# A change to a kernel

A Trainium2 kernel in raw Bass. Each change is traced through the code before it is run; then its result is given, and at the end why.

## The inputs

From the reference program:

~~~python
D_MODEL = 1024
BATCH = 1
SEQ = 1024
DEPTH = 2
DEC_BATCH = 8
DEC_SEQ = 4
PAST_LEN = 2048
PAGE_SIZE = 128
N_A = DEPTH // 2
N_B = DEPTH - N_A
POOL_WINDOWS = (2, 4, 8, 16)
N_POOL_GROUPS = len(POOL_WINDOWS)
W_A = 2 * D_MODEL
GW = W_A // N_POOL_GROUPS
POOL_BUF = max(POOL_WINDOWS) - 1
HEAD_DIM = 64
N_HEADS = D_MODEL // HEAD_DIM
W_B = N_HEADS * HEAD_DIM
Q_BLOCK = 128
EPS = 1e-6
NEG = -1e30
F_BIAS_CENTER = 3.0
kernel_name = 'yoco_pool_forgetting_attention_step'
_drawn_inputs = setup_inputs
def setup_inputs(seed: int = 0) -> dict:
    key = jax.random.key(seed)
    ks = jax.random.split(key, 24)
    f32 = jnp.float32
    n_pages = PAST_LEN // PAGE_SIZE
    n_used = DEC_BATCH * n_pages
    n_phys = n_used + n_used // 4
    nrm = lambda k, s, sc: jax.random.normal(k, s, f32) * sc
    page_table = jax.random.permutation(ks[0], n_phys)[:n_used].reshape(DEC_BATCH, n_pages).astype(jnp.int32)
    kv_w = jnp.concatenate([
        nrm(ks[1], (D_MODEL, 2 * W_B), D_MODEL ** -0.5),
        nrm(ks[2], (D_MODEL, N_HEADS), 0.1 * D_MODEL ** -0.5)], axis=1)
    return {
        'x_prompt': nrm(ks[3], (BATCH, SEQ, D_MODEL), 1.0),
        'x_sample': nrm(ks[4], (DEC_BATCH, DEC_SEQ, D_MODEL), 1.0),
        'state_pool': nrm(ks[5], (N_A, DEC_BATCH, POOL_BUF, W_A), 1.0),
        'cache_k': nrm(ks[6], (n_phys, PAGE_SIZE, N_HEADS, HEAD_DIM), 1.0),
        'cache_v': nrm(ks[7], (n_phys, PAGE_SIZE, N_HEADS, HEAD_DIM), 1.0),
        'cache_logf': jax.nn.log_sigmoid(F_BIAS_CENTER + nrm(ks[8], (n_phys, PAGE_SIZE, N_HEADS), 0.5)),
        'page_table': page_table,
        'c_prompt': nrm(ks[9], (BATCH, D_MODEL), 1.0),
        'c_sample': nrm(ks[10], (DEC_BATCH, D_MODEL), 1.0),
        'ada_w': nrm(ks[11], (DEPTH, D_MODEL, 3 * D_MODEL), 0.5 * D_MODEL ** -0.5),
        'ada_b': nrm(ks[12], (DEPTH, 3 * D_MODEL), 0.02),
        'pre_g': 1.0 + nrm(ks[13], (DEPTH, D_MODEL), 0.05),
        'post_g': 1.0 + nrm(ks[14], (DEPTH, D_MODEL), 0.05),
        'a_in_w': nrm(ks[15], (N_A, D_MODEL, 2 * W_A), D_MODEL ** -0.5),
        'a_grp_w': nrm(ks[16], (N_A, N_POOL_GROUPS, GW, GW), GW ** -0.5),
        'a_scale': 1.0 + nrm(ks[17], (N_A, W_A), 0.1),
        'a_out_w': nrm(ks[18], (N_A, W_A, D_MODEL), W_A ** -0.5),
        'kv_g': 1.0 + nrm(ks[19], (D_MODEL,), 0.05),
        'kv_w': kv_w,
        'f_b': F_BIAS_CENTER + nrm(ks[20], (N_HEADS,), 0.5),
        'b_in_w': nrm(ks[21], (N_B, D_MODEL, 2 * W_B), D_MODEL ** -0.5),
        'b_out_w': nrm(ks[22], (N_B, W_B, D_MODEL), W_B ** -0.5),
    }
def setup_inputs(seed=0):
    import zlib
    import numpy as np
    out = dict(_drawn_inputs(seed))
    spreads = {}
    factors = {'cache_logf': 3.233, 'post_g': 2.787}
    for name, (base, spread) in spreads.items():
        noise = np.random.default_rng([zlib.crc32(name.encode()), seed]).standard_normal(out[name].shape)
        drawn = base * np.exp(spread * noise) if base else spread * noise
        out[name] = __import__('jax').numpy.asarray(drawn.astype(out[name].dtype))
    for name, factor in factors.items():
        out[name] = (out[name] * factor).astype(out[name].dtype)
    return out
~~~

## The kernel

This version passes the check below. Parts that the changes do not touch are left out, as marked.

~~~python
from contextlib import ExitStack
import concourse.bass as bass
from concourse import mybir
ALU = mybir.AluOpType
ACT = mybir.ActivationFunctionType
AX_X = mybir.AxisListType.X
F32 = mybir.dt.float32
F32R = mybir.dt.float32r
I32 = mybir.dt.int32
P = 128
D = 1024
KD = D // P
SEQ = 1024
QB = SEQ // P
NB = 8
NT = 4
NS = NB * NT
T = SEQ + NS
TT = QB + 1
# ... lines 20 to 22 left out
KA = W_A // P
# ... lines 24 to 29 left out
NCOND = 1 + NB
NH = 16
HD = 64
NP = NH // 2
PAGE = 128
NPG = 16
PAST = NPG * PAGE
NR = NH * NT
EPS = 1e-6
NEG = -1e30
BANK = 512
RAW = 2
SPL = 2
# ... lines 43 to 45 left out
QUAD = 32
TOKEN_GROUPS = ((0, 1, 2), (3, 4, 5), (6, 7, 8))
def rows_of(i):
    return P if i < QB else NS
# ... lines 50 to 64 left out
    dve.tensor_tensor(w["lo"][:, 0, 0:kt, :], w["raw"][:, 0, 0:kt, :], w["hi"][:, 0, 0:kt, :].bitcast(F32),
                      ALU.subtract).then_inc(w["split"], 1)
# ... lines 67 to 72 left out
        raw, hi, lo = (w[n][:, j % r, 0:kt, :] for n, r in (("raw", RAW), ("hi", SPL), ("lo", SPL)))
# ... lines 74 to 82 left out
        raw, high, low = (w[n][:, j % r, 0:kt, :] for n, r in (("raw", RAW), ("hi", SPL), ("lo", SPL)))
# ... lines 84 to 89 left out
def product(pe, w, j, kt, acc, act_hi, act_lo, k0, first=True, last=True, moving_ready=None):
    pe.wait_ge(w["split"], j + 1)
    hi, lo = w["hi"], w["lo"]
# ... lines 93 to 95 left out
        for s, (wt, act) in enumerate(((hi, act_hi), (hi, act_lo), (lo, act_hi))):
# ... lines 97 to 104 left out
def build(nc, x_prompt, x_sample, state_pool, cache_k, cache_v, cache_logf, page_table, c_prompt,
# ... lines 106 to 113 left out
    class Arena:
        def __init__(self, at):
            self.at = at
        def take(self, name, shape, dt=F32):
            n = size[dt]
            for d in shape[1:]:
                n *= d
            t = nc.alloc_sbuf_tensor_at(name, shape, dt, offset=self.at)
            self.at = (self.at + n + 31) // 32 * 32
            assert self.at <= top, (name, self.at - top)
            return t
    stage_sems = []
    def sem(name):
        stage_sems.append(nc.alloc_semaphore(name))
        return stage_sems[-1]
# ... lines 129 to 131 left out
    s_xout = [nc.alloc_semaphore(f"s_xout{i}") for i in range(2)]
# ... lines 133 to 138 left out
    gate_d = scratch("gate_d", (2, NCOND, D))
    g_d = scratch("g_d", (KA, P, T))
    x1_d = scratch("x1_d", (TT, P, D))
# ... lines 142 to 144 left out
    og_d = scratch("og_d", (NP, P, T))
# ... lines 146 to 149 left out
    yp = y_prompt.rearrange("a (t p) d -> p (a t) d", p=P)
    ys = y_sample.rearrange("b t d -> (b t) d")
# ... lines 152 to 160 left out
    ident = keep.take("ident", [P, P])
# ... lines 162 to 169 left out
    act_at = keep.at
    actH = keep.take("actH", [P, KA, T], F32R)
    actL_at = keep.at
    actL = keep.take("actL", [P, KA, T], F32R)
    free = keep.at
# ... lines 175 to 178 left out
    ps = ctx.enter_context(nc.psum_tensor("ps", [P, 8, BANK], F32))
# ... lines 180 to 190 left out
    def chainer(name):
        s, n = sem(name), [0]
        def link(eng, ins):
            n[0] += 1
            ins.then_inc(s, 1)
            eng.wait_ge(s, n[0])
        return link
    def b_t(ap):
        return ap[:, :, 1:NCOND].unsqueeze(3).broadcast_to([P, KD, NB, NT])
    class NormedTranspose:
# ... lines 201 to 218 left out
        def pe(self, pe, x_tok, x_ready, x_count, lo=0, hi=None):
            nt, hi = len(self.targets), len(self.rounds) if hi is None else hi
# ... lines 221 to 247 left out
        def pool(self, pool, lo=0, hi=None):
# ... lines 249 to 251 left out
        def dve(self, dve, link, lo=0, hi=None):
            tmp, hi = self.tmp, len(self.rounds) if hi is None else hi
# ... lines 254 to 276 left out
            for k0, A, B in self.targets:
                hi, lo = (x[:, k0:k0 + KD, SEQ:T] for x in (actH, actL))
                v = t.rearrange("p (k b t) -> p k b t", k=KD, b=NB)
                s4 = src.rearrange("p (k b t) -> p k b t", k=KD, b=NB)
                for k in range(KD):
                    if B is not None:
                        bc = A[:, k, 1:NCOND].unsqueeze(2).broadcast_to([P, NB, NT])
                        ins = dve.tensor_tensor(v[:, k], s4[:, k], bc, ALU.mult)
# ... lines 285 to 287 left out
                if B is not None:
                    for k in range(KD):
                        bc = B[:, k, 1:NCOND].unsqueeze(2).broadcast_to([P, NB, NT])
                        ins = dve.tensor_tensor(v[:, k], v[:, k], bc, ALU.add)
# ... lines 292 to 295 left out
    def stage_entry():
# ... lines 297 to 310 left out
        ss = a.take("ss1", [P, TT])
        rstd = a.take("rstd1", [P, TT])
        SLOT = T * 4
# ... lines 314 to 320 left out
        junk = Arena(actL_at + (KD + 2) * SLOT).take("junk1", [P, D])
# ... lines 322 to 350 left out
        s_x = [sem(f"s_x{i}") for i in range(3)]
# ... lines 352 to 355 left out
        s_ss_init, s_ss, s_var, s_std, s_xn = (sem(n) for n in ("s_ss_init", "s_ss", "s_var", "s_std", "s_xn"))
# ... lines 357 to 360 left out
        s_sz, s_g = sem("s_sz"), sem("s_g")
        s_gout = [sem(f"s_gout{i}") for i in range(2)]
        link, plink = chainer("dve_chain1"), chainer("pool_chain1")
# ... lines 364 to 368 left out
        with nc.Block() as block:
            @block.sync
            def _(sp):
# ... lines 372 to 410 left out
            def _(pool):
                pool.memset(ident[:, :], 0.0).then_inc(s_id, 1)
                pool.wait_ge(s_id, 1)
                pool.affine_select(out=ident[:, :], in_=ident[:, :], compare_op=ALU.not_equal, fill=1.0,
                                   base=0, pattern=[[-1, P]], channel_multiplier=1).then_inc(s_const, 1)
                pool.memset(scT[:, :, :], 0.0).then_inc(s_const, 1)
                for t in range(HIST):
                    pool.memset(inv[:, t:t + 1], 1.0 / (t + 1)).then_inc(s_inv, 1)
                split_range(pool, w, jobs, 0, 2)
                normed.pool(pool)
                pool.wait_ge(normed.turned, len(normed.rounds) + 1)
                for i in range(2):
                    pool.memset(U[:, i, 0:HIST], 0.0).then_inc(s_pad, 1)
                    pool.memset(win[:, i, :], 0.0).then_inc(s_pad, 1)
                split_range(pool, w, jobs, 2, len(jobs))
            @block.tensor
            def _(pe):
# ... lines 428 to 515 left out
            def _(act):
# ... lines 517 to 524 left out
                for q, tiles in enumerate(X3):
                    act.wait_ge(s_x[q], 32 if q == 2 else 16)
                    for i in tiles:
# ... lines 528 to 530 left out
                        act.activation(junk[0:r, :], x_tok[0:r, i, :], ACT.Square,
                                       accum_out=ss[0:r, i:i + 1]).then_inc(s_ss, 1)
# ... lines 533 to 592 left out
            def _(dve):
                def add_bias(n):
                    r = n * (KD + 1) + KD
                    row = ada[r % 3][:, 0:BANK]
# ... lines 597 to 599 left out
                def modulation(n, l):
# ... lines 601 to 605 left out
                    for q in range(2):
                        k = slice(4 * q, 4 * q + 4)
                        ins = dve.scalar_tensor_tensor(
# ... lines 609 to 635 left out
                for n, (kind, gr, i) in enumerate(kinds):
                    j = gr * GT + i
                    u = U[:, j % 2]
                    if kind == "u":
# ... lines 640 to 647 left out
                        while step < size_w:
                            lo = 2 * step - 1
# ... lines 650 to 707 left out
    class GroupTranspose:
# ... lines 709 to 776 left out
        def dve_sample(self, dve, link):
# ... lines 778 to 785 left out
            for k0, A, B in self.targets:
                hi, lo = (x[:, k0:k0 + KD, SEQ:T] for x in (actH, actL))
                for k in range(KD):
                    if B is not None:
                        bc = A[:, k, 1:NCOND].unsqueeze(2).broadcast_to([P, NB, NT])
                        ins = dve.tensor_tensor(v[:, k], s4[:, k], bc, ALU.mult)
# ... lines 792 to 794 left out
                if B is not None:
                    for k in range(KD):
                        bc = B[:, k, 1:NCOND].unsqueeze(2).broadcast_to([P, NB, NT])
                        ins = dve.tensor_tensor(v[:, k], v[:, k], bc, ALU.add)
# ... lines 799 to 801 left out
    def stage_token_out(layer, mat, nk, load, x_src, targets):
# ... lines 803 to 805 left out
        mov = Arena(a.at).take(f"mov_{tag}", [P, 4, T])
        y = a.take(f"y_{tag}", [P, 3, D])
        x_in = a.take(f"x_in_{tag}", [P, 3, D])
        G = a.take(f"G_{tag}", [P, 2, D])
        postg_at = a.at
        postg = a.take(f"postg_{tag}", [P, D])
        junk = Arena(postg_at).take(f"junk_{tag}", [P, D])
        tmp = a.take(f"tmp_{tag}", [P, 4, 3 * P])
        ss = a.take(f"ss_{tag}", [P, 2, TT])
        rstd = a.take(f"rstd_{tag}", [P, 2, TT])
        jobs = [mat[k * P:(k + 1) * P, :].rearrange("p (a n) -> p a n", a=KD) for g in TOKEN_GROUPS for k in range(nk)]
        s_in = [sem(f"s_in_{tag}{i}") for i in range(4)]
        s_high, s_low = sem(f"s_high_{tag}"), sem(f"s_low_{tag}")
        s_g, s_gs, s_G, s_init = (sem(f"{n}_{tag}") for n in ("s_gin", "s_gsin", "s_G", "s_init"))
        s_x = [sem(f"s_x{i}_{tag}") for i in range(3)]
        s_y, s_ya, s_yd = (sem(f"{n}_{tag}") for n in ("s_y", "s_ya", "s_yd"))
        s_ss, s_ss2, s_var, s_std = (sem(f"{n}_{tag}") for n in ("s_ss", "s_ss2", "s_var", "s_std"))
        s_scaled, s_new, s_xn, s_out = sem(f"s_scaled_{tag}"), sem(f"s_new_{tag}"), sem(f"s_xn_{tag}"), s_xout[layer]
        link = chainer(f"dve_chain_{tag}")
        normed = GroupTranspose(tag, targets, tmp) if targets else None
        each = 2 if targets else 1
        with nc.Block() as block:
            @block.sync
            def _(sp):
                for g, tiles in enumerate(TOKEN_GROUPS):
                    for k in range(nk):
                        stream_weight(sp, w, g * nk + k, jobs[g * nk + k])
                        if g == 0:
                            if k >= 4:
                                sp.wait_ge(s_low, k - 3)
                            sp.dma_start(mov[:, k % 4], load[k]).then_inc(s_in[k % 4], 16)
                        if g == 0 and k == 4:
                            sp.dma_start(G[:, 0, :], gate_d[layer, 0:1, :].broadcast_to([P, D])).then_inc(s_g, 16)
                            sp.dma_start(postg[:, :], post_g[layer:layer + 1, :].broadcast_to([P, D])).then_inc(s_g, 16)
                            for b in range(NB):
                                sp.dma_start(G[b * NT:(b + 1) * NT, 1, :],
                                             gate_d[layer, 1 + b:2 + b, :].broadcast_to([NT, D])).then_inc(s_gs, 16)
                        if k == nk - (1 if g == 0 else 2):
                            if g == 0:
                                sp.wait_ge(s_low, nk)
                            elif normed:
                                sp.wait_ge(normed.turned, g * KD)
                            else:
                                sp.wait_ge(s_new, 3 * g)
                            for i, t in enumerate(tiles):
                                sp.dma_start(x_in[0:rows_of(t), i, :], x_src(t)).then_inc(s_x[i], 16)
            @block.gpsimd
            def _(pool):
                split_weights(pool, w, jobs)
                if normed:
                    normed.pool(pool, len(TOKEN_GROUPS) - 1)
            @block.tensor
            def _(pe):
                for g, tiles in enumerate(TOKEN_GROUPS):
                    for k in range(nk):
                        j = g * nk + k
                        pe.wait_ge(w["split"], j + 1)
                        if g == 0:
                            pe.wait_ge(s_low, k + 1)
                        hi, lo = (w[n][:, j % SPL].rearrange("p a n -> p (a n)") for n in ("hi", "lo"))
                        for i, t in enumerate(tiles):
                            n, at = 3 * g + i, slice(t * P, t * P + rows_of(t))
                            if k == 0 and n >= 4:
                                pe.wait_ge(s_ya, n - 3)
                                pe.wait_ge(s_yd, n - 3)
                                if normed and i == 0 and g >= 2:
                                    pe.wait_ge(normed.full, len(targets) * KD * (g - 1))
                            for s, (act, wt) in enumerate(((actH, hi), (actH, lo), (actL, hi))):
                                for c in range(2):
                                    mm = pe.matmul(ps[0:rows_of(t), 2 * (n % 4) + c, :], act[:, k, at],
                                                   wt[:, c * BANK:(c + 1) * BANK],
                                                   start=k == 0 and s == 0, stop=k == nk - 1 and s == 2)
                            if i < 2 and k == nk - 1:
                                mm.then_inc(s_y, 1)
                        mm.then_inc(w["used"], 1)
                        if normed and g and 5 <= k < 5 + KD:
                            normed.pe(pe, g - 1, k - 5, x_in, s_xn)
                if normed:
                    g = len(TOKEN_GROUPS) - 1
                    for k in range(KD):
                        normed.pe(pe, g, k, x_in, s_xn)
                    normed.pe_sample(pe, x_in)
# ... lines 888 to 893 left out
            def _(act):
# ... lines 895 to 900 left out
                for g, tiles in enumerate(TOKEN_GROUPS):
# ... lines 902 to 907 left out
                    for i, t in enumerate(tiles):
# ... lines 909 to 914 left out
                        act.activation(junk[0:r, :], y[0:r, i, :], ACT.Square,
                                       accum_out=ss[0:r, 0, t:t + 1]).then_inc(s_ss, 1)
# ... lines 917 to 919 left out
                    for i, t in enumerate(tiles):
                        r, n = rows_of(t), 3 * g + i
                        act.wait_ge(s_new, n + 1)
                        if normed:
# ... lines 924 to 926 left out
                            act.activation(junk[0:r, :], y[0:r, i, :], ACT.Square,
                                           accum_out=ss[0:r, 1, t:t + 1]).then_inc(s_ss2, 1)
# ... lines 929 to 936 left out
            def _(dve):
# ... lines 938 to 980 left out
    def stage_projections():
# ... lines 982 to 1006 left out
        link, alink = chainer("dve_chain4"), chainer("act_chain4")
# ... lines 1008 to 1020 left out
        with nc.Block() as block:
            @block.sync
            def _(sp):
                with nc.allow_non_contiguous_dma(reason="one value a head"):
                    sp.dma_start(fb[:, :], f_b.rearrange("(h a) -> h a", a=1)).then_inc(s_fb, 16)
                sp.dma_start(pt[:, :], page_table.rearrange("(a b) g -> a (b g)", a=1)).then_inc(s_pt, 16)
                sp.wait_ge(s_pt, 16)
                reg = sp.alloc_register("page4")
                for j, src in enumerate(jobs):
                    stream_weight(sp, w, j, src)
                    for t in range(4 * j, min(4 * j + 4, NB * NPG)):
                        sp.reg_load(reg, pt[0:1, t:t + 1])
                        page = bass.ds(sp.snap(reg, min_val=0, max_val=n_phys - 1), 1)
                        sp.dma_start(LF[:, t % NPG, t // NPG * NH:(t // NPG + 1) * NH],
                                     cache_logf[page].rearrange("a k h -> (a k) h")).then_inc(s_lfc, 16)
                sp.wait_ge(s_lfc, 16 * NB * NPG)
            @block.gpsimd
            def _(pool):
                split_weights(pool, w, jobs)
            @block.tensor
            def _(pe):
                late = None
                for n, x in enumerate(kinds):
                    if n >= 2:
                        was = kinds[n - 2]
                        if was[0] == "f":
                            pe.wait_ge(s_fx, 1)
                        else:
                            pe.wait_ge(s_o, order[was] + 1)
                    product(pe, w, n, KD, acc[n % 2], actH, actL, 0 if x[0] in "kvf" else KD)
                    if late:
                        pe.wait_ge(s_o, order[late] + 1)
                        rows.pe(pe, turn[late], o[:, order[late] % 2])
                    late = x if x[0] in "kv" else None
                pe.wait_ge(s_lf, 1)
                pe.wait_ge(s_F, 1)
                pe.wait_ge(s_o, len(tiles))
                for i in range(TT):
                    r = rows_of(i)
                    mm = pe.transpose(ps[0:r, 0, i * NH:(i + 1) * NH], lfT[:, i * P:i * P + r], ident[0:NH, 0:NH])
                for i in range(QB):
                    mm = pe.transpose(ps[:, 0, (TT + i) * NH:(TT + i + 1) * NH], F[:, i * P:(i + 1) * P],
                                      ident[0:NH, 0:NH])
                mm.then_inc(s_lT, 1)
            @block.scalar
            def _(act):
                split_first_high(act, w, jobs[0])
                late = None
                for n, x in enumerate(kinds):
                    if x[0] == "f":
                        act.wait_ge(s_fx, 1)
                        alink(act, act.activation(fe[:, :], fx[:, :], ACT.Abs))
                        alink(act, act.activation(fe[:, :], fe[:, :], ACT.Exp, scale=-1.0))
                        act.activation(fe[:, :], fe[:, :], ACT.Ln, bias=1.0).then_inc(s_fe, 1)
                        continue
                    m = order[x]
                    act.wait_ge(w["used"], n + 1)
                    if outs_before[x]:
                        act.wait_ge(s_oout[m % 2], 16 * outs_before[x])
                    if m >= 2 and tiles[m - 2][0] in "kv":
                        act.wait_ge(rows.turned, 3 * (turn[tiles[m - 2]] + 1))
                    dst, src = as_thirds(o[:, m % 2]), thirds(acc[n % 2])
                    if x[0] == "z":
                        act.activation(dst, src, ACT.Silu).then_inc(s_o, 1)
                    elif x[0] == "q":
                        act.activation(dst, src, ACT.Copy, scale=HD ** -0.5).then_inc(s_o, 1)
                    else:
                        act.copy(dst, src).then_inc(s_o, 1)
                    if late:
                        store_rows(act, late)
                    late = x if x[0] in "kv" else None
                    if x[0] in store:
                        act.wait_ge(s_o, m + 1)
                        act.dma_start(store[x[0]][x[1]], o[:, m % 2]).then_inc(s_oout[m % 2], 16)
                act.wait_ge(s_F, 1)
                act.wait_ge(s_lrow, 1)
                act.dma_start(negF_d, fe[:, 0:SEQ]).then_inc(s_lout, 16)
                act.dma_start(lfp, lrow[:, 0:QB, :]).then_inc(s_lout, 16)
                act.dma_start(lfs, lrow[0:NS, QB, :]).then_inc(s_lout, 16)
                act.wait_ge(s_lout, 48)
                for i in range(2):
                    act.wait_ge(s_oout[i], 16 * count[i])
                    act.wait_ge(s_tout[i], 32 * NP)
            @block.vector
            def _(dve):
                split_first_low(dve, w, jobs[0])
                dve.memset(F[:, :], 1.0).then_inc(s_ones, 1)
                for n, x in enumerate(kinds):
                    if x[0] == "f":
                        dve.wait_ge(w["used"], n + 1)
                        dve.wait_ge(s_fb, 16)
                        dve.tensor_scalar(as_thirds(fx[:, :]), acc[n % 2][0:NH, :, 0:CH], fb[:, 0:1], None,
                                          ALU.add).then_inc(s_fx, 1)
                        dve.wait_ge(s_fe, 1)
                        dve.wait_ge(s_fx, 1)
                        link(dve, dve.tensor_scalar(fx[:, :], fx[:, :], 0.0, None, ALU.min))
                        dve.tensor_tensor(lfT[:, :], fx[:, :], fe[:, :], ALU.subtract).then_inc(s_lf, 1)
                        dve.wait_ge(s_lf, 1)
                        dve.wait_ge(s_ones, 1)
                        link(dve, dve.tensor_tensor_scan(fx[:, 0:SEQ], F[:, :], lfT[:, 0:SEQ], 0.0,
                                                         op0=ALU.mult, op1=ALU.add))
                        link(dve, dve.tensor_scalar(fe[:, 0:SEQ], fx[:, 0:SEQ], -1.0, None, ALU.mult))
                        dve.tensor_copy(F[:, :], fx[:, 0:SEQ]).then_inc(s_F, 1)
                    elif x[0] in "kv":
                        t = turn[x]
                        if t >= 2:
                            dve.wait_ge(s_tout[t % 2], 32 * (t // 2))
                        rows.dve(dve, t, tk[:, t % 2])
                dve.wait_ge(s_lT, 1)
                link(dve, dve.tensor_copy(lrow[:, 0:QB, :], ps[:, 0, 0:QB * NH].rearrange("p (i h) -> p i h", h=NH)))
                link(dve, dve.tensor_copy(lf_s[:, :], ps[0:NS, 0, QB * NH:TT * NH]))
                link(dve, dve.tensor_copy(Ftok[:, :, :], ps[:, 0, TT * NH:(TT + QB) * NH].rearrange(
                    "p (i h) -> p i h", h=NH)))
                dve.tensor_copy(lrow[0:NS, QB, :], lf_s[:, :]).then_inc(s_lrow, 1)
    def stage_attention():
        a = Arena(act_at)
        HG, QUAD = 4, 32
# ... lines 1138 to 1164 left out
        B = a.take("B", [P, 2, PAST + NS])
# ... lines 1166 to 1175 left out
        X = b.take("X", [NS, NB, NH])
# ... lines 1177 to 1181 left out
        LT, G = B[:, 0, 0:PAST + NT], B[:, 1, :]
# ... lines 1183 to 1198 left out
        def row(R, u):
# ... lines 1200 to 1222 left out
        s_lT5, s_LT, s_X, s_newf, s_G, s_Gd = (sem(n) for n in ("s_lT5", "s_LT", "s_X", "s_newf", "s_G", "s_Gd"))
# ... lines 1224 to 1232 left out
        link, plink = chainer("dve_chain5"), chainer("pool_chain5")
# ... lines 1234 to 1245 left out
        with nc.Block() as block:
            @block.sync
            def _(sp):
                def query_load(p, what):
# ... lines 1250 to 1253 left out
                    sp.dma_start(dst[:, i], src[p, :, 0:SEQ]).then_inc(s_qk[i], 16)
                def forget_load(p, h):
# ... lines 1256 to 1258 left out
                    sp.dma_start(nF[:, i, h], negF_d[2 * p + h:2 * p + h + 1, :].broadcast_to([P, SEQ])).then_inc(
                        s_nF[i], 16)
                def gate_load(p):
# ... lines 1262 to 1264 left out
                    sp.dma_start(zT[:, i], zT_d[p, :, 0:SEQ]).then_inc(s_z[i], 16)
# ... lines 1266 to 1270 left out
                sp.dma_start(q_s[:, :, :], qT_d[:, :, SEQ:T].rearrange("k p n -> p k n")).then_inc(s_set, 16)
                sp.dma_start(k_s[:, :, :], kT_d[:, :, SEQ:T].rearrange("k p n -> p k n")).then_inc(s_set, 16)
                sp.dma_start(z_s[:, :, :], zT_d[:, :, SEQ:T].rearrange("k p n -> p k n")).then_inc(s_set, 16)
# ... lines 1274 to 1278 left out
                def bias_load(bq):
# ... lines 1280 to 1283 left out
                    for q in range(HG):
                        at = bq * NH + q * NH // HG
                        sp.dma_start(B[q * QUAD:q * QUAD + NR // HG, bq % 2, :],
                                     G_d[at:at + NH // HG, :].unsqueeze(1).broadcast_to([NH // HG, NT, PAST + NS])).then_inc(
# ... lines 1288 to 1318 left out
            def _(pool):
# ... lines 1320 to 1329 left out
                pool.affine_select(out=v, in_=v, compare_op=ALU.is_ge, fill=0.0, base=NT - 1,
                                   pattern=[[NT, NB], [0, NH]], channel_multiplier=-1).then_inc(s_c, 1)
# ... lines 1332 to 1336 left out
                pool.affine_select(out=v, in_=v, compare_op=ALU.is_ge, fill=0.0, base=-(NS - NT),
                                   pattern=[[0, P // NT], [1, n]], channel_multiplier=0).then_inc(s_c, 1)
# ... lines 1339 to 1344 left out
                def reciprocals(R, u):
# ... lines 1346 to 1348 left out
                    for h in range(2):
                        pool.tensor_scalar(diag[:, R % 2, u, h, :], ident[:, :], rinv[:, R % 2, u, h:h + 1], None,
                                           ALU.mult).then_inc(s_diag, 1)
# ... lines 1352 to 1363 left out
            def _(pe):
# ... lines 1365 to 1370 left out
                def scores(R, c):
                    i, b0, w, _ = chunk(R, c)
# ... lines 1373 to 1391 left out
                def values(R, c):
                    i, b0, w, _ = chunk(R, c)
# ... lines 1394 to 1452 left out
                def side(s, what, r, part):
# ... lines 1454 to 1468 left out
                    else:
                        pe.wait_ge(s_dexp, r + 1)
                        for g in range(KG):
                            at = (KG * part + g) * P
                            mm = pe.transpose(ps[:, 6, g * P:(g + 1) * P], Sd[:, r % 2, at:at + P], ident[:, :])
# ... lines 1474 to 1504 left out
            @block.scalar
            def _(act):
                act.wait_ge(s_lT5, 1)
                act.wait_ge(s_c, 1)
                act.copy(LT[:, 0:PAST].rearrange("p (b n) -> p b n", b=4), ps[:, 0:4, :]).then_inc(s_LT, 1)
                act.wait_ge(s_newf, 1)
                act.copy(LT[:, PAST:PAST + NT], ps[:, 4, 0:NT]).then_inc(s_LT, 1)
                act.wait_ge(s_G, 1)
                act.dma_start(G_d, G[:, :]).then_inc(s_Gd, 16)
                def exps(R, u, h):
                    t = Sb[:, R % 2, h, row(R, u)]
                    act.wait_ge(s_max, 2 * R + u + 1)
                    act.activation(t, t, ACT.Exp, bias=nmax[:, R % 2, u, h:h + 1],
                                   accum_out=rsum[:, R % 2, u, h:h + 1]).then_inc(s_exp, 1)
                def probs_out(R, c, h):
# ... lines 1520 to 1523 left out
                    act.copy(PT[:, n % 2, h, 0:w * P], ps[:, 2, 0:w * P]).then_inc(s_PTe, 1)
                for u, h in ((LONG, 0), (LONG, 1), (SHORT, 0), (SHORT, 1)):
                    exps(0, u, h)
                for s in range(STEPS):
                    R, k = s // 4, s % 4
                    r, work = s // UN - 1, side_work(s)
                    if s < PAGES:
# ... lines 1531 to 1533 left out
                        act.copy(KT[:, s // KG % 2, 0:4, s % KG * P:(s % KG + 1) * P],
# ... lines 1535 to 1537 left out
                    if work and work[0] == "probs":
                        act.wait_ge(s_side, sides_before[s] + 1)
                        h = KG * work[2]
                        act.copy(PTd[:, h:h + KG, :, :],
                                 ps[:, 6, :].rearrange("p (g q r) -> p g q r", g=KG, q=HG)).then_inc(s_side_read, 1)
                    if work and work[0] == "new":
                        act.wait_ge(s_side, sides_before[s] + 1)
                        act.copy(PTn[:, :], ps[0:NS, 6, 0:P]).then_inc(s_side_read, 1)
# ... lines 1546 to 1561 left out
                    if 0 <= r < NB and s % UN == 2:
                        st = dstat[:, r % 2]
                        act.wait_ge(s_dmax, r + 1)
                        act.activation(Sd[:, r % 2, :], Sd[:, r % 2, :], ACT.Exp, bias=st[:, 0:1],
                                       accum_out=st[:, 1:2]).then_inc(s_dexp, 1)
                    if 0 <= r < NP and s % UN == 2:
                        act.wait_ge(s_gate, 4 * (r + 1))
                        act.dma_start(og_d[r, :, 0:SEQ], ogp[:, r % 2]).then_inc(s_ogd[r % 2], 16)
                act.wait_ge(s_side_read, sides_before[STEPS])
                act.dma_start(og_d[:, :, SEQ:T].rearrange("k p n -> p k n"), ogs[:, :, :]).then_inc(s_ogd[0], 16)
                act.wait_ge(s_ogd[0], 16 * (NP // 2 + 1))
                act.wait_ge(s_ogd[1], 16 * (NP // 2))
            @block.vector
            def _(dve):
                dve.wait_ge(s_c, 1)
                dve.tensor_tensor(X[:, :, :], bm[:, :, :], lf_s[:, :].unsqueeze(1).broadcast_to([NS, NB, NH]),
                                  ALU.mult).then_inc(s_X, 1)
                dve.tensor_reduce(tsel[:, :], ident[0:NS, 0:NS].rearrange("p (b t) -> p t b", t=NT), AX_X,
                                  ALU.add).then_inc(s_X, 1)
                def logits(R, c):
# ... lines 1582 to 1588 left out
                    for h in range(2):
                        dve.scalar_tensor_tensor(out=Sb[:, R % 2, h, at:at + w * P],
                                                 in0=nF[:, p % 2, h, b0 * P:(b0 + w) * P],
                                                 scalar=Ftok[:, i, 2 * p + h:2 * p + h + 1], in1=ps[:, h, 0:w * P],
                                                 op0=ALU.add, op1=ALU.add).then_inc(s_bias, 1)
                def row_max(R, u):
                    dve.wait_ge(s_mask, 2 * R + u + 1)
                    dve.tensor_reduce(nmax[:, R % 2, u, :], Sb[:, R % 2, :, row(R, u)], AX_X, ALU.max,
                                      negate=True).then_inc(s_max, 1)
                def invert(R, u):
                    dve.wait_ge(s_exp, 4 * R + 2 * u + 2)
                    dve.reciprocal(rinv[:, R % 2, u, :], rsum[:, R % 2, u, :]).then_inc(s_rinv, 1)
                def gate(R):
# ... lines 1602 to 1608 left out
                    at = slice(i, QB - i, QB - 1 - 2 * i)
                    og, z = (x[:, p % 2].rearrange("p (i n) -> p i n", n=P)[:, at, :] for x in (ogp, zT))
                    o, inv = (ps[:, 5, x * P:(x + 2) * P].rearrange("p (i n) -> p i n", n=P) for x in (0, 2))
                    link(dve, dve.tensor_tensor(z, inv, z, ALU.mult))
                    dve.tensor_tensor(og, o, z, ALU.mult).then_inc(s_gate, 1)
                def page_rows(j):
# ... lines 1615 to 1620 left out
                    at = slice(KG * g * P, KG * (g + 1) * P)
                    dve.tensor_tensor(Sd[:, bq % 2, at], ps[:, 3, :], B[:, bq % 2, at], ALU.add).then_inc(s_rowe, 1)
                    dve.wait_ge(s_rowe, j + 1)
                    link(dve, dve.tensor_reduce(pmax[:, bq % 2, g:g + 1], Sd[:, bq % 2, at], AX_X, ALU.max))
                def new_rows(bq):
                    new = slice(PAST, PAST + NS)
                    dve.tensor_tensor(Sd[:, bq % 2, new], ps[:, 6, 0:NS], B[:, bq % 2, new], ALU.add).then_inc(s_side_read, 1)
                    dve.wait_ge(s_side_read, sides_before[UN * (bq + 1)] + 1)
                    link(dve, dve.tensor_tensor(Sd[:, bq % 2, new], Sd[:, bq % 2, new],
                                                nmask[:, NS - NT - NT * bq:2 * NS - NT - NT * bq], ALU.add))
                    link(dve, dve.tensor_reduce(pmax[:, bq % 2, NGR:NGR + 1], Sd[:, bq % 2, new], AX_X, ALU.max))
                dve.wait_ge(s_LT, 2)
                n = PAST + NT
                link(dve, dve.tensor_tensor_scan(LT[:, :], one[:, 0:1].broadcast_to([P, n]), LT[:, :], 0.0,
                                                 op0=ALU.mult, op1=ALU.add))
                dve.tensor_scalar(G[:, 0:PAST], LT[:, 0:PAST], LT[:, n - 1:n], -1.0, ALU.subtract, ALU.mult)
                dve.tensor_scalar(G[:, PAST:PAST + NS].rearrange("p (b t) -> p b t", b=NB),
                                  LT[:, PAST:n].unsqueeze(1).broadcast_to([P, NB, NT]), LT[:, n - 1:n], -1.0,
                                  ALU.subtract, ALU.mult).then_inc(s_G, 1)
# ... lines 1640 to 1646 left out
                for h in range(2):
                    for c in range(2):
                        r, at = slice(h * HD, (h + 1) * HD), (2 * c + h) * NT
                        dve.tensor_copy(qblk[r, c::2, :, at:at + NT],
                                        q_s[r, c::2, :].rearrange("p k (b t) -> p k b t", t=NT)).then_inc(s_qst, 1)
                dve.wait_ge(s_c, 2)
                link(dve, dve.tensor_reduce(nmask[:, :], mpre[:, :, :].rearrange("p h c -> p c h"), AX_X, ALU.add))
                link(dve, dve.tensor_scalar(nmask[:, :], nmask[:, :], 1.0, -NEG, ALU.subtract, ALU.mult))
                invert(0, LONG)
                for s in range(STEPS):
# ... lines 1657 to 1664 left out
                    if R < RN and k == 0:
                        invert(R, SHORT)
                        if R + 1 < RN:
                            row_max(R + 1, LONG)
                    if work:
                        what, n, part = work
                        if what == "score":
                            dve.wait_ge(s_side, sides_before[s] + 1)
                            new_rows(n)
                        elif what == "sample":
                            dve.wait_ge(s_side, sides_before[s] + 1)
                            o4 = ps[:, 6, 0:GC].rearrange("p (c q i t) -> p c q i t", c=2, q=HG, t=NT)
                            for c in range(2):
                                for h in range(2):
                                    rows, at = slice(h * HD, (h + 1) * HD), slice(n * NT, (n + 1) * NT)
                                    ins = dve.tensor_tensor(ogs[rows, c::2, at], o4[rows, c, :, 2 * c + h, :],
                                                            z_s[rows, c::2, at], ALU.mult)
                            ins.then_inc(s_side_read, 1)
                    if R + 1 < RN and k == 1:
                        logits(R + 1, 2)
                    if R + 2 < RN and k >= 2:
                        logits(R + 2, k - 2)
                    if s > KG and s % KG == 1 and s <= PAGES + 1:
                        page_rows(s // KG - 1)
                    if k == 0 and 0 < R <= RN:
                        gate(R - 1)
                    if R + 1 < RN and k == 2:
                        row_max(R + 1, SHORT)
                    if R + 1 < RN and k == 3:
                        invert(R + 1, LONG)
                    if 0 <= r < NB and s % UN == 1:
                        dve.tensor_reduce(dstat[:, r % 2, 0:1], pmax[:, r % 2, 0:NGR + 1], AX_X, ALU.max,
                                          negate=True).then_inc(s_dmax, 1)
# ... lines 1698 to 1703 stand in the diff
                    [(0, kvg, None), (KD, modA[:, 1], modB[:, 1])])
    end_stage()
    stage_projections()
# ... lines 1707 to 1713 stand in the diff
        "kv_w", "f_b", "b_in_w", "b_out_w"]
_OUTS = [(1, SEQ, D), (NB, NT, D), (1, 1, HIST, W_A), (1, NB, HIST, W_A), (1, SEQ, NH, HD), (1, SEQ, NH, HD),
         (1, SEQ, NH), (NB, NT, NH, HD), (NB, NT, NH, HD), (NB, NT, NH)]
def kernel(**inputs):
    import numpy as _np
    import concourse.bacc as _bacc
    from concourse import mybir as _mybir
    from concourse.bass_utils import run_bass_kernel_spmd as _run
    nc = _bacc.Bacc("TRN2", target_bir_lowering=False, num_devices=1)
    arrays, args = {}, []
    for name in _INS:
        a = _np.ascontiguousarray(inputs[name])
        arrays[f"in_{name}_dram"] = a
        args.append(nc.dram_tensor(f"in_{name}_dram", a.shape, _mybir.dt.from_np(a.dtype), kind="ExternalInput").ap())
    for i, shape in enumerate(_OUTS):
        args.append(nc.dram_tensor(f"out_{i}_dram", shape, _mybir.dt.float32, kind="ExternalOutput").ap())
    build(nc, *args)
    r = _run(nc, [arrays], core_ids=[0])
    return tuple(r.results[0][f"out_{i}_dram"] for i in range(len(_OUTS)))
~~~

## The check

Each version is built for the chip and then run in the instruction-level simulator with its race detector on. The run must end, and the outputs must be finite and agree with the reference within bounds. A version can fail by a data race, a semaphore race, a deadlock, NaN or inf, wrong values, a read of memory that it has not written, or a refusal by the build. The simulator fills memory that was never written with NaN and refuses most reads of bytes that still belong to an earlier tile.

## Change 1, to the kernel above

~~~diff
--- before.py
+++ after.py
@@ -1698,6 +1698,172 @@
                     if 0 <= r < NB and s % UN == 3:
                         dve.wait_ge(s_dexp, r + 1)
                         dve.reciprocal(dstat[:, r % 2, 2:3], dstat[:, r % 2, 1:2]).then_inc(s_dinv, 1)
+    def stage_last():
+        a = Arena(free)
+        raw_at = a.at
+        raw = a.take("raw_l", [P, KD, D])
+        part = Arena(raw_at).take("part_l", [P, 2, BANK])
+        samp = a.take("samp_l", [P, KD, NS])
+        G = a.take("G_l", [P, 2, D])
+        sel = a.take("sel_l", [P, NS])
+        ss = a.take("ss_l", [P, TT])
+        rstd = a.take("rstd_l", [P, TT])
+        postg = Arena(a.at).take("postg_l", [P, D])
+        junk = a.take("junk_l", [P, D])
+        mov = Arena(a.at).take("mov_l", [P, 4, T])
+        y = a.take("y_l", [P, 3, D])
+        x_in = a.take("x_in_l", [P, 3, D])
+        half = KD * T * 4
+        hi = Arena(act_at + half).take("w_hi_l", [P, KD, D], F32R)
+        lo = Arena(actL_at + half).take("w_lo_l", [P, KD, D], F32R)
+        ORDER = (0, 1, 2, 3, 4, 5, 6, QB, 7)
+        FIRST = 3
+        PAIR = {t: t % 4 for t in range(7)}
+        PAIR[QB], PAIR[7] = 0, 1
+        PART = 3
+        s_raw, s_samp = [sem(f"s_raw{i}") for i in range(4)], sem("s_samp")
+        s_mov = [sem(f"s_mov{i}") for i in range(4)]
+        s_x = [sem(f"s_lx{i}") for i in range(3)]
+        s_store = [sem(f"s_store{i}") for i in range(3)]
+        s_wh, s_split, s_high, s_low = sem("s_wh"), sem("s_wsplit"), sem("s_mhigh"), sem("s_mlow")
+        s_g, s_gs, s_G, s_init = sem("s_lg"), sem("s_lgs"), sem("s_lG"), sem("s_linit")
+        s_y, s_py, s_pa, s_pd = sem("s_ly"), sem("s_py"), sem("s_pa"), sem("s_pd")
+        s_ss, s_var, s_std, s_scaled, s_new = (sem(n) for n in ("s_lss", "s_lvar", "s_lstd", "s_lscaled", "s_lnew"))
+        link = chainer("dve_chain_l")
+        with nc.Block() as block:
+            @block.sync
+            def _(sp):
+                for k in range(KD):
+                    sp.dma_start(raw[:, k, :], b_out_w[0][k * P:(k + 1) * P, :]).then_inc(s_raw[k % 4], 16)
+                    if k >= 4:
+                        sp.wait_ge(s_low, k - 3)
+                    sp.dma_start(mov[:, k % 4], og_d[k]).then_inc(s_mov[k % 4], 16)
+                sp.dma_start(samp[:, :, :], og_d[:, :, SEQ:T].rearrange("k p n -> p k n")).then_inc(s_samp, 16)
+                sp.dma_start(G[:, 0, :], gate_d[1, 0:1, :].broadcast_to([P, D])).then_inc(s_g, 16)
+                sp.dma_start(postg[:, :], post_g[1:2, :].broadcast_to([P, D])).then_inc(s_g, 16)
+                for b in range(NB):
+                    sp.dma_start(G[b * NT:(b + 1) * NT, 1, :], gate_d[1, 1 + b:2 + b, :].broadcast_to([NT, D])).then_inc(s_gs, 16)
+                sp.wait_ge(s_low, KD)
+                for m in range(3):
+                    sp.dma_start(x_in[:, m, :], x1_d[ORDER[m]]).then_inc(s_x[m], 16)
+                for m, t in enumerate(ORDER):
+                    r = rows_of(t)
+                    sp.wait_ge(s_new, m + 1)
+                    sp.dma_start(yp[:, t, :] if t < QB else ys, y[0:r, m % 3, :]).then_inc(s_store[m % 3], 16)
+                    if m + 3 < TT:
+                        u = ORDER[m + 3]
+                        sp.dma_start(x_in[0:rows_of(u), m % 3, :], x1_d[u, 0:rows_of(u)]).then_inc(s_x[m % 3], 16)
+                for i in range(3):
+                    sp.wait_ge(s_store[i], 16 * 3)
+            @block.gpsimd
+            def _(pool):
+                for k in range(1, KD):
+                    pool.wait_ge(s_raw[k % 4], 16 * (k // 4 + 1))
+                    pool.tensor_copy(hi[:, k, :], raw[:, k, :]).then_inc(s_wh, 1)
+                    pool.wait_ge(s_wh, k + 1)
+                    if k == 1:
+                        pool.wait_ge(s_split, 1)
+                    pool.tensor_tensor(lo[:, k, :], raw[:, k, :], hi[:, k, :].bitcast(F32),
+                                       ALU.subtract).then_inc(s_split, 1)
+            @block.tensor
+            def _(pe):
+                def passes(t, k):
+                    r, at = rows_of(t), slice(t * P, t * P + rows_of(t))
+                    for s, (act, wt) in enumerate(((actH, hi), (actH, lo), (actL, hi))):
+                        for c in range(2):
+                            mm = pe.matmul(ps[0:r, 2 * PAIR[t] + c, :], act[:, k, at], wt[:, k, c * BANK:(c + 1) * BANK],
+                                           start=k == 0 and s == 0, stop=k == KD - 1 and s == 2)
+                    return mm
+                def sample_strips():
+                    pe.wait_ge(s_samp, 16)
+                    for i in range(KD // 4):
+                        for c in range(2):
+                            for q in range(4):
+                                k = 4 * i + q
+                                mm = pe.matmul(ps[q * QUAD:(q + 1) * QUAD, 2 * PART + c, :], samp[:, k, :],
+                                               raw[:, k, c * BANK:(c + 1) * BANK], start=i == 0, stop=i == KD // 4 - 1)
+                    return mm
+                def sample_sum():
+                    pe.wait_ge(s_pa, 1)
+                    pe.wait_ge(s_pd, 1)
+                    for c in range(2):
+                        mm = pe.matmul(ps[0:NS, 2 * PAIR[QB] + c, :], sel[:, :], part[:, c, :], start=True, stop=True)
+                    return mm
+                for k in range(KD):
+                    pe.wait_ge(s_split, k + 1)
+                    pe.wait_ge(s_low, k + 1)
+                    for t in range(FIRST):
+                        mm = passes(t, k)
+                        if k == KD - 1:
+                            mm.then_inc(s_y, 1)
+                for t in range(FIRST, 7):
+                    if t >= 4:
+                        pe.wait_ge(s_scaled, t - 3)
+                    for k in range(KD):
+                        mm = passes(t, k)
+                    mm.then_inc(s_y, 1)
+                pe.wait_ge(s_scaled, 4)
+                sample_strips().then_inc(s_py, 1)
+                pe.wait_ge(s_scaled, 6)
+                for k in range(KD):
+                    mm = passes(7, k)
+                    if k == 1:
+                        sample_sum().then_inc(s_y, 1)
+                mm.then_inc(s_y, 1)
+            @block.scalar
+            def _(act):
+                act.wait_ge(s_raw[0], 16)
+                act.copy(hi[:, 0, :], raw[:, 0, :]).then_inc(s_wh, 1)
+                for k in range(KD):
+                    act.wait_ge(s_mov[k % 4], 16 * (k // 4 + 1))
+                    act.copy(actH[:, k, :], mov[:, k % 4]).then_inc(s_high, 1)
+                act.wait_ge(s_init, 1)
+                act.wait_ge(s_G, 1)
+                for m, t in enumerate(ORDER):
+                    r = rows_of(t)
+                    if t == QB:
+                        act.wait_ge(s_py, 1)
+                        act.copy(part[:, 0, :], ps[:, 2 * PART, :]).then_inc(s_pa, 1)
+                    act.wait_ge(s_y, m + 1)
+                    if m:
+                        act.wait_ge(s_ss, m)
+                    act.activation(junk[0:r, :].rearrange("p (c n) -> p c n", c=2), ps[0:r, 2 * PAIR[t]:2 * PAIR[t] + 2, :],
+                                   ACT.Square, accum_out=ss[0:r, m:m + 1]).then_inc(s_ss, 1)
+                    act.wait_ge(s_var, m + 1)
+                    act.activation(rstd[:, m:m + 1], rstd[:, m:m + 1], ACT.Sqrt).then_inc(s_std, 1)
+            @block.vector
+            def _(dve):
+                dve.wait_ge(s_wh, 1)
+                dve.tensor_tensor(lo[:, 0, :], raw[:, 0, :], hi[:, 0, :].bitcast(F32), ALU.subtract).then_inc(s_split, 1)
+                for k in range(KD):
+                    dve.wait_ge(s_high, k + 1)
+                    dve.tensor_tensor(actL[:, k, :], mov[:, k % 4], actH[:, k, :].bitcast(F32),
+                                      ALU.subtract).then_inc(s_low, 1)
+                dve.memset(ss[:, :], 1.0).then_inc(s_init, 1)
+                link(dve, dve.tensor_reduce(sel[:, :], ident[:, :].rearrange("p (q j) -> p j q", q=4), AX_X, ALU.add))
+                dve.wait_ge(s_g, 32)
+                dve.wait_ge(s_gs, 16 * NB)
+                link(dve, dve.tensor_tensor(G[:, 0], G[:, 0], postg[:, :], ALU.mult))
+                dve.tensor_tensor(G[0:NS, 1], G[0:NS, 1], postg[0:NS, :], ALU.mult).then_inc(s_G, 1)
+                dve.wait_ge(s_G, 1)
+                for m, t in enumerate(ORDER):
+                    r, v = rows_of(t), rstd[:, m:m + 1]
+                    if t == QB:
+                        dve.wait_ge(s_py, 1)
+                        dve.tensor_copy(part[:, 1, :], ps[:, 2 * PART + 1, :]).then_inc(s_pd, 1)
+                    dve.wait_ge(s_ss, m + 1)
+                    dve.tensor_scalar(v, ss[:, m:m + 1], 1.0 / D, EPS, ALU.mult, ALU.add).then_inc(s_var, 1)
+                    dve.wait_ge(s_std, m + 1)
+                    link(dve, dve.reciprocal(v, v))
+                    if m >= 3:
+                        dve.wait_ge(s_store[m % 3], 16 * (m // 3))
+                    row = y[0:r, m % 3, :].rearrange("p (c n) -> p c n", c=2)
+                    dve.scalar_tensor_tensor(out=row, in0=ps[0:r, 2 * PAIR[t]:2 * PAIR[t] + 2, :], scalar=v[0:r],
+                                             in1=G[0:r, t // QB, :].rearrange("p (c n) -> p c n", c=2),
+                                             op0=ALU.mult, op1=ALU.mult).then_inc(s_scaled, 1)
+                    dve.wait_ge(s_scaled, m + 1)
+                    dve.wait_ge(s_x[m % 3], 16 * (m // 3 + 1))
+                    dve.tensor_tensor(y[0:r, m % 3, :], y[0:r, m % 3, :], x_in[0:r, m % 3, :], ALU.add).then_inc(s_new, 1)
     stage_entry()
     end_stage()
     stage_token_out(0, a_out_w[0], 2 * KD, g_d, lambda t: x_p[:, t, :] if t < QB else x_s,
@@ -1707,7 +1873,7 @@
     end_stage()
     stage_attention()
     end_stage()
-    stage_token_out(1, b_out_w[0], KD, og_d, lambda t: x1_d[t, 0:rows_of(t)], None)
+    stage_last()
     ctx.close()
 _INS = ["x_prompt", "x_sample", "state_pool", "cache_k", "cache_v", "cache_logf", "page_table", "c_prompt",
         "c_sample", "ada_w", "ada_b", "pre_g", "post_g", "a_in_w", "a_grp_w", "a_scale", "a_out_w", "kv_g",
~~~

### Trace

1. Hunks in order.
 - The new `stage_last()` allocates `raw`, `part` (over the start of `raw`), `samp`, `G`, `sel`, `ss`, `rstd`, `postg` (over `junk`), `mov` (over `y`/`x_in`), and `hi`/`lo` in the upper halves of actH/actL. Its tables ORDER/PAIR name the PSUM pairs, and it adds its own semaphores and one chainer.
 - Sync loads `raw`, `mov`, `samp`, `G`, `postg`, `x_in` and stores `y`.
 - Pool splits weight chunks 1..7.
 - PE does three passes per tile, the sample strips and their sum.
 - Act makes `hi[:,0]` and actH, takes squares and roots, and copies half of `part`.
 - DVE makes `lo[:,0]`, actL and `sel`, and does the normalisation.
 - The last hunk replaces the layer-1 `stage_token_out` call.

2. Space. From `free`: raw 32768, samp 1024, G 8192, sel 128, ss 64, rstd 64, junk 4096, y 12288, x_in 12288, in all 70912. actH and actL are 16*1056*4 = 67584 each, 135168 together. The sum is 206080. The Trainium skill's SBUF page gives about 208 KiB usable, which leaves about 6,800 for what `keep` holds below `act_at`. Those lines and `top` are left out, so the total cannot be finished. The visible `keep` name `ident` is 512 bytes. `hi` needs 32768 inside a half of 33792, so it does not run past actH. `mov` takes 16896, covering `y` and 4608 bytes of `x_in`, and stays within their 24576.

3. Overlays. Does `x_in` overwrite `mov` early? `sp.wait_ge(s_low, KD)` precedes its loads, and s_low 8 follows every DVE read and, through s_high, every Act read. `y` is written by DVE only after s_std, which descends from s_y and so from PE's wait for s_low 8. `junk` over `postg`: Act waits `s_G` 1, posted after both products that read `postg`. `part` over `raw[:,0]`: its writers wait s_py, which fires after the last strip matmul. PE had already taken all eight s_split counts, so the splitters had read `raw`. These are ordered as long as the semaphores mean what the code intends.

4. PSUM. Tiles 0..3 use pairs 0..3 and tiles 4..6 use 0..2. Tile 4 waits s_scaled 1, tile 6 waits 3. The strips write banks 6, 7 after s_scaled 4, so tile 3 has been read. The sum writes pair 0 after s_scaled 6, past tile 4's 5; tile 7 writes pair 1 after 6, which is tile 5. Act copies bank 6 while DVE copies bank 7. Strips in quadrants q each begin with start at i = 0, so the bits of other quadrants are untouched. No bank meets two engines at once.

5. Sample operands. `samp` and `raw` are F32, `sel` and `part` F32. Each strip writes 32 rows at 0/32/64/96, in distinct column tiles. `sel` is identity summed over q: row p selects p mod 32, so the matmul adds the four quadrants. DVE links `sel` before its later s_pd. The values are sound.

6. Store and x_in counts. The x_in load m+3 is issued after s_new m+1, and DVE had already waited s_x[m%3] before that increment. Store m+3 follows DVE's wait on s_store for store m. `s_mov[k%4]` is reused only after s_low k-3, which implies Act's earlier wait on that slot. Each of these has one outstanding transfer per semaphore.

7. `s_raw`, by the same test. The loop is `sp.dma_start(raw[:, k, :], ...).then_inc(s_raw[k % 4], 16)` and only afterwards `if k >= 4: sp.wait_ge(s_low, k - 3)`. Trips 0..3 have no wait. At k = 4 the raw load is issued first, so raw0 and raw4 are both outstanding on s_raw[0]. Act's `act.wait_ge(s_raw[0], 16)` asks for raw0 alone. The Trainium skill's DMA page says that two DMAs in flight sharing a semaphore can satisfy such a wait with part of each, and that completion is not FIFO per issuing engine. Trip 5 is the same: raw5 follows s_low 1, which says nothing about Pool's `s_raw[1]` wait. So a wait for 16 can be met by different increments.

8. `s_wh`. Writers: Act `act.copy(hi[:, 0, :], raw[:, 0, :]).then_inc(s_wh, 1)` and Pool `pool.tensor_copy(hi[:, k, :], raw[:, k, :]).then_inc(s_wh, 1)` from k = 1. Is Pool's first increment behind Act's? Pool at k = 1 waits only `s_raw[1]` 16 and then copies. Its waits `s_wh, 2` and `s_split, 1` both come after that increment. raw0 and raw1 are separate DMAs on separate semaphores, and two engines' streams are unordered. So s_wh may reach 1 from Pool while Act is still copying `hi[:,0]`.

9. Consequence. `dve.wait_ge(s_wh, 1)` is meant for Act's copy and is followed by a read of `hi[:,0]` and `raw[:,0]`. If Pool's increment meets it, DVE reads `hi[:,0]` unwritten or half written. The memory race follows from the ambiguous wait; the wait itself is the root. Later trips are sound: Pool's `s_wh, k + 1` reaches 2 only with both. s_split is deliberately ordered for k = 1.

10. Other semaphores. s_py, s_pa, s_pd, s_G, s_var and s_std have one writer and in-order counts. s_ss is Act only. s_g totals 32 and s_gs 128, each waited at its total. No cycle: Pool at k = 1 needs s_split 1, which needs only Act's hi0 and DVE; sync's s_low needs Act and DVE, neither of which waits for PE there.

11. Weighing. Two faults of one kind stand: s_raw[0..3] carry two outstanding DMAs against an intermediate wait, and s_wh takes unordered increments from Act and Pool against DVE's wait for 1. Both belong to the stage's first instructions and do not depend on data. A data race on `hi[:,0]` could be the report instead, and a checker that treats one queue's DMAs as ordered would pass over step 7 but not step 8. The unseen space total is a smaller risk. The forecast is a semaphore race.

Verdict before the run: it fails with a semaphore race (chance of passing: 13 in 100).

### Result

The version failed with a semaphore race.

~~~text
SemaphoreRace: Activation (I-22765) waits for semaphore $107 s_raw0 >= 16, which can be met by SP (I-22241) (incremented it to 16) and also by SP (I-22249) (incremented it to 32): on hardware the wait may pass after either.
~~~

## Trying a fix

Step 7 found it: s_raw0 is $107, Activation waits for 16, and SP's loads of chunks 0 and 4 raise it to 16 and 32. One semaphore per chunk also frees Pool's waits. Step 8's s_wh slip is mended by moving Pool's s_split wait ahead of its copy.

~~~diff
--- before.py
+++ after.py
@@ -1722,5 +1722,5 @@
         PAIR[QB], PAIR[7] = 0, 1
         PART = 3
-        s_raw, s_samp = [sem(f"s_raw{i}") for i in range(4)], sem("s_samp")
+        s_raw, s_samp = [sem(f"s_raw{i}") for i in range(KD)], sem("s_samp")
         s_mov = [sem(f"s_mov{i}") for i in range(4)]
         s_x = [sem(f"s_lx{i}") for i in range(3)]
@@ -1735,5 +1735,5 @@
             def _(sp):
                 for k in range(KD):
-                    sp.dma_start(raw[:, k, :], b_out_w[0][k * P:(k + 1) * P, :]).then_inc(s_raw[k % 4], 16)
+                    sp.dma_start(raw[:, k, :], b_out_w[0][k * P:(k + 1) * P, :]).then_inc(s_raw[k], 16)
                     if k >= 4:
                         sp.wait_ge(s_low, k - 3)
@@ -1759,9 +1759,9 @@
             def _(pool):
                 for k in range(1, KD):
-                    pool.wait_ge(s_raw[k % 4], 16 * (k // 4 + 1))
+                    pool.wait_ge(s_raw[k], 16)
+                    if k == 1:
+                        pool.wait_ge(s_split, 1)
                     pool.tensor_copy(hi[:, k, :], raw[:, k, :]).then_inc(s_wh, 1)
                     pool.wait_ge(s_wh, k + 1)
-                    if k == 1:
-                        pool.wait_ge(s_split, 1)
                     pool.tensor_tensor(lo[:, k, :], raw[:, k, :], hi[:, k, :].bitcast(F32),
                                        ALU.subtract).then_inc(s_split, 1)
~~~

Each s_raw semaphore now receives one load, so 16 has one meaning. Pool's first s_wh increment follows s_split 1, hence DVE's wait for s_wh 1. No cycle arises: s_split 1 needs only chunk 0, Act and DVE. Four more semaphores are taken, likely within the limit. The space total and the completion of the x1_d stores rest on left-out lines; these are the remaining risks, and a pass is likely. Chance of passing: 83 in 100.

The patched version passed the check.

The pass confirms that one semaphore per chunk removes the reported ambiguity and that the space and the four extra semaphores are found, which the forecast had left open; it was not run on a chip. The check also reported no fault over the `x1_d` stores, whose completion rests on lines left out. The fault is cured. Given up is the overlap of Pool's copy of `hi[:, 1, :]` with Act's and DVE's work on chunk 0. The `s_wh` hunk was never tested alone, so no run shows that it was needed.

## Why change 1 failed

The deciding rule is that, where a wait counts a DMA's increment, a later increment which it did not count is safe only if it is ordered after that wait or after the increments that the wait counted. The load of `raw[:, 4, :]` is ordered after neither. The Trainium skill's DMA page gives the ground: engines finish independently, so a chip could let Act copy stale `raw`; that outcome was not run. Before the change, weights came through `stream_weight`, whose left-out body likely ordered the reuse.

The trace in hindsight. Step 7 decided it and holds. Step 2 rested on left-out lines for `keep` and `top`; its 206080 recounts, and the patched version, with the same allocations, settles that the build finds the space. Step 8's fault on `s_wh` also holds by the code, but was not reported. In the patched version Pool's first `s_wh` increment follows `s_split` 1, which DVE posts only after its own wait for `s_wh` 1. Step 11's doubt about a checker that orders one queue's DMAs is settled: it flagged two increments from SP.

To carry over. When a new load loop rotates a few semaphores over more transfers, check that each transfer which an earlier wait does not count is issued only after a wait implying that the consumer already passed that earlier wait, or that all the increments which it counted have arrived; a wait placed after the reusing DMA, or one that covers another buffer, does not by itself do that.
